# A change to a kernel

A Trainium2 kernel in Tile. Each change is traced through the code before it is run; then its result is given, and at the end why.

## The inputs

From the reference program:

~~~python
D_MODEL = 1024
BATCH = 1
SEQ = 2048
DEPTH = 1
D_PLE = 256
D_MIX = 2 * D_MODEL
ATT_HEADS = 16
ATT_KV_HEADS = 2
ATT_HEAD_DIM = 64
ATT_WIDTH = ATT_HEADS * ATT_HEAD_DIM
ATT_KV_WIDTH = ATT_KV_HEADS * ATT_HEAD_DIM
WINDOW = 128
BLOCK = 128
ROPE_DIM = ATT_HEAD_DIM // 4
ROPE_THETA = 500000.0
GLA_WIDTH = D_MIX - ATT_WIDTH
GLA_HEADS = 4
GLA_V_DIM = GLA_WIDTH // GLA_HEADS
GLA_K_DIM = GLA_V_DIM // 2
GLA_QK_WIDTH = GLA_HEADS * GLA_K_DIM
GLA_GATE_RANK = 16
GLA_GATE_NORMALIZER = 16.0
GLA_CHUNK = 64
EPS = 1e-6
SPLITS = (ATT_WIDTH, ATT_KV_WIDTH, ATT_KV_WIDTH,
          GLA_QK_WIDTH, GLA_QK_WIDTH, GLA_WIDTH,
          GLA_GATE_RANK,
          ATT_WIDTH, GLA_WIDTH)
D_IN_PROJ = sum(SPLITS)
kernel_name = 'hymba_swa_sink_gla_ple_block'
_first_inputs = setup_inputs
_drawn_inputs = setup_inputs
def setup_inputs(seed: int = 0) -> dict:
    key = jax.random.key(seed)
    ks = jax.random.split(key, 16)
    nrm = lambda k, shape, scale: jax.random.normal(k, shape, jnp.float32) * scale
    x = nrm(ks[0], (BATCH, SEQ, D_MODEL), 1.0)
    p = nrm(ks[1], (DEPTH, BATCH, SEQ, D_PLE), 1.0)
    positions = jnp.broadcast_to(jnp.arange(SEQ, dtype=jnp.int32), (BATCH, SEQ))
    return {
        'x': x,
        'p': p,
        'positions': positions,
        'norm_mix': 1.0 + nrm(ks[2], (DEPTH, D_MODEL), 0.02),
        'w_in': nrm(ks[3], (DEPTH, D_MODEL, D_IN_PROJ), D_MODEL ** -0.5),
        'attn_sinks': nrm(ks[4], (DEPTH, ATT_HEADS), 0.5),
        'w_gate_up': nrm(ks[5], (DEPTH, GLA_GATE_RANK, GLA_QK_WIDTH), GLA_GATE_RANK ** -0.5),
        'b_gate': nrm(ks[6], (DEPTH, GLA_QK_WIDTH), 0.1),
        'gla_norm': 1.0 + nrm(ks[7], (DEPTH, GLA_V_DIM), 0.02),
        'w_out': nrm(ks[8], (DEPTH, D_MIX, D_MODEL), D_MIX ** -0.5),
        'ple_norm': 1.0 + nrm(ks[9], (DEPTH, D_MODEL), 0.02),
        'w_ple_gate': nrm(ks[10], (DEPTH, D_MODEL, D_MODEL), D_MODEL ** -0.5),
        'w_ple_proj': nrm(ks[11], (DEPTH, D_PLE, D_MODEL), D_PLE ** -0.5),
        'final_norm': 1.0 + nrm(ks[12], (D_MODEL,), 0.02),
    }
def setup_inputs(seed=0):
    import zlib
    import numpy as np
    out = dict(_first_inputs(seed))
    spreads = {}
    factors = {'norm_mix': 3.774,
     'attn_sinks': 8.0,
     'b_gate': 3.459,
     'gla_norm': 7.882,
     'ple_norm': 8.0,
     'final_norm': 2.89}
    for name, (base, spread) in spreads.items():
        noise = np.random.default_rng([zlib.crc32(name.encode()), seed]).standard_normal(out[name].shape)
        drawn = base * np.exp(spread * noise) if base else spread * noise
        out[name] = __import__('jax').numpy.asarray(drawn.astype(out[name].dtype))
    for name, factor in factors.items():
        out[name] = (out[name] * factor).astype(out[name].dtype)
    return out
def setup_inputs(seed=0):
    import zlib
    import numpy as np
    out = dict(_drawn_inputs(seed))
    spreads = {}
    factors = {'attn_sinks': 25.338,
     'gla_norm': 8.595,
     'ple_norm': 200.0,
     'final_norm': 24.174,
     'p': 3.599,
     'w_ple_gate': 5.126,
     'w_ple_proj': 3.595}
    for name, (base, spread) in spreads.items():
        noise = np.random.default_rng([zlib.crc32(name.encode()), seed]).standard_normal(out[name].shape)
        drawn = base * np.exp(spread * noise) if base else spread * noise
        out[name] = __import__('jax').numpy.asarray(drawn.astype(out[name].dtype))
    for name, factor in factors.items():
        out[name] = (out[name] * factor).astype(out[name].dtype)
    return out
~~~

## The kernel

This version passes the check below. Parts that the changes do not touch are left out, as marked.

~~~python
import math
from contextlib import ExitStack
import numpy as np
import concourse.bass as bass
import concourse.tile as tile
from concourse import mybir
from concourse.masks import make_identity
from concourse._compat import with_exitstack
F32 = mybir.dt.float32
F32R = mybir.dt.float32r
BF16 = mybir.dt.bfloat16
I32 = mybir.dt.int32
# ... lines 13 to 16 left out
P = 128
S = 2048
D = 1024
KD = D // P
NT = S // P
HT = NT // 2
HTOK = HT * P
DPLE = 256
# ... lines 25 to 31 left out
SW = 272
@with_exitstack
def hybrid_block_kernel(
    ctx: ExitStack,
    tc: tile.TileContext,
    x, p_in, pos, norm_mix, w_in, sinks, w_gate_up, b_gate, gla_norm,
    w_out, ple_norm, w_ple_gate, w_ple_proj, final_norm, out,
):
    nc = tc.nc
    act, dve, pool, pe = nc.scalar, nc.vector, nc.gpsimd, nc.tensor
    PSUM = bass.MemoryType.PSUM
    dram = ctx.enter_context(tc.tile_pool(name="dram", bufs=1, space=bass.MemoryType.DRAM))
    yts = [dram.tile([P, 16, P], F32, name=f"yts{t}") for t in range(NT)]
    hs = [dram.tile([P, D], F32, name=f"hs{t}") for t in range(NT)]
    cp = ctx.enter_context(tc.tile_pool(name="cp", bufs=1))
    psum = ctx.enter_context(tc.tile_pool(name="psum", bufs=2, space=PSUM))
    def pt(tag, shape=(P, 512), dtype=F32, bufs=2):
        return psum.tile(list(shape), dtype, name=tag, tag=tag, bufs=bufs)
    identr = cp.tile([P, P], F32R, name="identr")
    ident = identr.bitcast(F32)
    with tc.tile_pool(name="idp", bufs=1) as idp:
# ... lines 53 to 55 left out
    def split(h, l, src, eng=None):
        act.activation(h, src, AF.Copy)
        (eng or dve).tensor_tensor(l, src, h, op=ALU.subtract)
    def rms_scale(ss, n):
        r = small.tile([P, 1], F32, name="rms", tag="rms", bufs=4)
        pool.tensor_scalar(r, ss, 1.0 / n, EPS, op0=ALU.mult, op1=ALU.add)
        pool.tensor_tensor(r, r, mhalf, op=ALU.pow)
        return r
    small = ctx.enter_context(tc.tile_pool(name="small", bufs=2))
# ... lines 65 to 67 left out
    act.activation(warm, mhalf, AF.Square)
    def gemm(ps, lhs_h, lhs_l, rhs_h, rhs_l, nk):
        for k in range(nk):
            pe.matmul(ps, lhs_h(k), rhs_h(k), start=(k == 0), stop=False)
            pe.matmul(ps, lhs_h(k), rhs_l(k), start=False, stop=False)
            pe.matmul(ps, lhs_l(k), rhs_h(k), start=False, stop=(k == nk - 1))
    p2p = {}
# ... lines 75 to 88 stand in the diff
        eng.tensor_tensor(o, i0, i1, op=ALU.add)
# ... lines 90 to 124 stand in the diff
        kvp = kvs.enter_context(tc.tile_pool(name="kvp", bufs=1, side="right"))
        rawp = p1.enter_context(tc.tile_pool(name="rawp", bufs=3))
        wps = [p1.enter_context(tc.tile_pool(name=f"wp{i}", bufs=1)) for i in range(2)]
        up = p1.enter_context(tc.tile_pool(name="up", bufs=1))
        c1 = p1.enter_context(tc.tile_pool(name="c1", bufs=1))
        wk = p1.enter_context(tc.tile_pool(name="wk", bufs=1))
        uth = up.tile([P, KD, HTOK], F32R, name="uth")
        utl = up.tile([P, KD, HTOK], F32R, name="utl")
# ... lines 133 to 137 left out
        dall = c1.tile([P, 4, NT, 2], F32, name="dall")
# ... lines 139 to 141 left out
        def w2(name, dtype=F32, shape=(P, 512)):
            return wk.tile(list(shape), dtype, name=name, tag="w2", bufs=6)
        def w4(name, dtype=F32, shape=(P, 1024)):
            return wk.tile(list(shape), dtype, name=name, tag="w4", bufs=4)
        def w1(name, dtype=F32, shape=(P, 256)):
            return wk.tile(list(shape), dtype, name=name, tag="w1", bufs=8)
# ... lines 148 to 156 left out
        csC = c1.tile([P, NT, 16], F32, name="csC")
        csS = c1.tile([P, NT, 16], F32, name="csS")
        def constants():
# ... lines 160 to 170 left out
            nc.sync.dma_start(sk, sinks.partition_broadcast(P))
            dve.tensor_scalar_mul(nsk, sk, -1.0)
            with nc.allow_non_contiguous_dma(reason="small"):
                nc.sync.dma_start(bg, b_gate.rearrange("(h p) -> p h", p=P))
            nc.sync.dma_start(gn, gla_norm.partition_broadcast(P))
# ... lines 176 to 181 left out
            for i in range(4):
                sl = slice(32 * i, 32 * i + 16)
                if i % 2 == 0:
                    act.activation(wup[sl, :], wu0[sl, :], AF.Copy)
                else:
                    act.activation(wu1[sl, :], wu0[sl, :], AF.Copy)
                    dve.tensor_tensor(wup[sl, :], wu0[sl, :], wu1[sl, :], op=ALU.subtract)
            pos_f = wk.tile([16, P], F32, name="pos_f", tag="w1", bufs=8)
            dve.tensor_copy(pos_f, pos_i)
            pp = pt("t")
            pe.transpose(pp[:, 0:16], pos_f, ident[0:16, 0:16])
            post = wk.tile([P, 16], F32, name="post", tag="w1", bufs=8)
            dve.tensor_copy(post, pp[:, 0:16])
            NF = 8
            ra_t = kvp.tile([P, 16, NT, NF], F32, name="ra_t", tag="pq", bufs=1)
            ki = w2("ki", I32, (P, NT, NF))
            if True:
# ... lines 199 to 202 left out
                dve.tensor_tensor(ang, fr, post.unsqueeze(2).broadcast_to([P, NT, NF]), op=ALU.mult)
                dve.tensor_scalar_mul(tmp, ang, 1.0 / (2 * math.pi))
# ... lines 205 to 210 left out
                dve.tensor_tensor(kl, kf, kh, op=ALU.subtract)
                c_1 = 6.28125
                c_2 = float(np.float32(round((2 * math.pi - c_1) * 2.0 ** 20) / 2.0 ** 20))
                c_3 = 2 * math.pi - c_1 - c_2
                dve.scalar_tensor_tensor(r, kh, -c_1, ang, op0=ALU.mult, op1=ALU.add)
                dve.scalar_tensor_tensor(r, kl, -c_1, r, op0=ALU.mult, op1=ALU.add)
                dve.scalar_tensor_tensor(r, kh, -c_2, r, op0=ALU.mult, op1=ALU.add)
                dve.scalar_tensor_tensor(r, kl, -c_2, r, op0=ALU.mult, op1=ALU.add)
                dve.scalar_tensor_tensor(r, kf, -c_3, r, op0=ALU.mult, op1=ALU.add)
                PI = float(np.nextafter(np.float32(math.pi), np.float32(0)))
# ... lines 221 to 224 left out
                dve.tensor_tensor(tmp, sh, sh, op=ALU.mult)
                for j in range(2):
                    dve.tensor_scalar(csC[:, :, 8 * j:8 * j + 8], tmp, -2.0, 1.0, op0=ALU.mult, op1=ALU.add)
                dve.tensor_scalar_mul(csS[:, :, 0:8], sn, -1.0)
                dve.tensor_copy(csS[:, :, 8:16], sn)
        def rope(q, nh, t):
            cb = csC[:, t, :].unsqueeze(1).broadcast_to([P, nh, 16])
            s0 = csS[:, t, 0:8].unsqueeze(1).broadcast_to([P, nh, 8])
            s1 = csS[:, t, 8:16].unsqueeze(1).broadcast_to([P, nh, 8])
            a = wk.tile([P, 4, 16], F32, name="ra", tag="ra", bufs=1)[:, 0:nh, :]
            b = wk.tile([P, 4, 16], F32, name="rb", tag="rb", bufs=1)[:, 0:nh, :]
            dve.tensor_tensor(a, q[:, :, 0:16], cb, op=ALU.mult)
            dve.tensor_tensor(b[:, :, 0:8], q[:, :, 8:16], s0, op=ALU.mult)
            dve.tensor_tensor(b[:, :, 8:16], q[:, :, 0:8], s1, op=ALU.mult)
# ... lines 239 to 259 stand in the diff
            gemm(ps[:, 0:n], lambda k: uth[:, k, ts_], lambda k: utl[:, k, ts_],
                 lambda k: w[0][:, k, c0:c0 + n], lambda k: w[1][:, k, c0:c0 + n], KD)
        def tr_gemm(ps, w, c0, q):
            ts_ = slice(q * 512, q * 512 + 512)
            gemm(ps, lambda k: w[0][:, k, c0:c0 + P], lambda k: w[1][:, k, c0:c0 + P],
                 lambda k: uth[:, k, ts_], lambda k: utl[:, k, ts_], KD)
        chains = []
        def tick():
            for c in list(chains):
                if next(c, True):
                    chains.remove(c)
        def spawn(c):
            chains.append(c)
        nm = c1.tile([P, D], F32, name="nm")
        xts = {}
        def u_load(half, lt):
            t = half * HT + lt
            if t not in xts:
                xts[t] = w4("xt")
                nc.sync.dma_start(xts[t], x[t * P:(t + 1) * P, :])
            return xts[t]
        def u_norm(half, lt):
            t = half * HT + lt
            xt = u_load(half, lt)
            junk = w2("junk", BF16, (P, 1024))
            ss = small.tile([P, 1], F32, name="ss", tag="ss", bufs=4)
            act.activation(junk, xt, AF.Square, accum_out=ss)
            rs = rms_scale(ss, D)
            xts[t] = (xt, rs)
        def u_scale(half, lt):
            xt, rs = xts[half * HT + lt]
            for sl in ((slice(0, 512), slice(512, 1024)) if half + lt == 0 else (slice(0, 1024),)):
                dve.scalar_tensor_tensor(xt[:, sl], xt[:, sl], rs, nm[:, sl], op0=ALU.mult, op1=ALU.mult)
        def u_tr(half, lt):
            xt, _ = xts.pop(half * HT + lt)
            for g in range(2):
                tp = pt("t")
                for j in range(4):
                    pe.transpose(tp[:, j * P:(j + 1) * P], xt[:, (4 * g + j) * P:(4 * g + j + 1) * P], ident)
                split(uth[:, 4 * g:4 * g + 4, lt * P:(lt + 1) * P],
                      utl[:, 4 * g:4 * g + 4, lt * P:(lt + 1) * P],
                      tp.rearrange("p (k n) -> p k n", k=4))
        vraw_prev = [None]
        def carry_kv():
            act.activation(kT[:, :, :, 0:P], kT[:, :, :, HT * P:(HT + 1) * P], AF.Copy)
            act.activation(vs[:, 0], vs[:, HT], AF.Copy)
        def section_a(half, lt, w):
            t = half * HT + lt
            ps = pt("acc")
            tok_gemm(ps, w, lt, 0, SW)
            ks = w1("ks", shape=(P, 2, 64))
            act.activation(ks, ps[:, 0:128].rearrange("p (h d) -> p h d", h=2), AF.Copy, scale=0.125)
# ... lines 312 to 315 left out
            yield
            rope(ks, 2, t)
            kst = w2("kst", F32R, (P, 2, 192))
            act.activation(kst[:, :, 0:64], ks, AF.Copy)
            pool.tensor_copy(kst[:, :, 128:192], kst[:, :, 0:64])
            dve.tensor_tensor(kst[:, :, 64:128], ks, kst[:, :, 0:64], op=ALU.subtract)
            split(vs[:, lt + 1, :, 0, :], vs[:, lt + 1, :, 1, :], vr, pool)
            if t > 0:
                dv = w1("dv", shape=(P, 2, 64))
                pool.tensor_tensor(dv, vr, vraw_prev[0], op=ALU.subtract)
# ... lines 326 to 336 left out
            tp = pt("t", dtype=F32R)
# ... lines 338 to 353 left out
        def att_tile(half, g, wq, lt, szas):
# ... lines 355 to 364 left out
            tp = pt("t", dtype=F32R)
# ... lines 366 to 397 left out
            tp = pt("t")
# ... lines 399 to 457 left out
        def v_block(wv, vt, lt):
            if lt % 4 == 0:
                vt[lt // 4] = w4("v", shape=(P, 4, 256))
            ps = pt("acc")
            tok_gemm(ps, wv, lt, 0, 256)
            act.activation(vt[lt // 4][:, lt % 4, :], ps[:, 0:256], AF.Copy)
# ... lines 464 to 467 left out
        def gla_prep(lt, qks, vt):
# ... lines 469 to 471 left out
            tp = pt("t")
            pe.transpose(tp[:, P:256], ki, ident)
            pe.matmul(tp[:, 0:P], ki, qd, start=True, stop=True)
            kt = w1("kt", F32R, (P, 2, P))
            split(kt[:, 0], kt[:, 1], tp[:, P:256])
            at = w1("at", F32R, (P, 2, P))
            atf = wk.tile([P, P], F32, name="atf", tag="atf", bufs=2)
            dve.tensor_tensor(atf, tp[:, 0:P], pmask, op=ALU.mult)
            split(at[:, 0], at[:, 1], atf, pool)
            qq = w1("qq", F32R, (P, 2, P))
            split(qq[:, 0], qq[:, 1], qd, pool)
            vv = w2("vv", F32R, (P, 2, 256))
            split(vv[:, 0], vv[:, 1], vt[lt // 4][:, l2, :])
            return kt, at, qq, vv
        def gla_tile(half, h, wz, lt, ops):
            t = half * HT + lt
            if t > 0:
                sd = w1("sd")
                dve.tensor_scalar(sd, st[:, h, :], dall[:, h, t - 1, 1:2], dall[:, h, t, 0:1],
                                  op0=ALU.mult, op1=ALU.mult)
                sh = w2("sh", F32R, (P, 2, 256))
                split(sh[:, 0], sh[:, 1], sd)
            yield
            kt, at, qq, vv = ops[lt]
            ps = pt("acc")
# ... lines 497 to 499 left out
            dve.scalar_tensor_tensor(m, m, 1.0, ps[:, 0:256], op0=ALU.add, op1=ALU.mult)
            pool.tensor_tensor(m, m, gn, op=ALU.mult)
            pk = pt("o")
# ... lines 503 to 507 left out
            po = pt("o")
# ... lines 509 to 512 left out
            ss = small.tile([P, 1], F32, name="ss", tag="ss", bufs=4)
            act.activation(y, po[:, 0:256], AF.Square, accum_out=ss)
            rs = rms_scale(ss, 256)
            dve.scalar_tensor_tensor(y, po[:, 0:256], rs, m, op0=ALU.mult, op1=ALU.mult)
            yield
            yield
            tq = pt("t")
            for j in range(2):
                pe.transpose(tq[:, j * P:(j + 1) * P], y[:, j * P:(j + 1) * P], ident)
            oy = w1("oyg", shape=(P, 2, P))
            act.activation(oy, tq[:, 0:256].rearrange("p (a n) -> p a n", a=2), AF.Copy)
            nc.sync.dma_start(yts[t][:, 8 + 2 * h:10 + 2 * h, :], oy)
        def run_chain(c):
# ... lines 526 to 531 stand in the diff
        nc.sync.dma_start(nm, norm_mix.partition_broadcast(P))
        pos_i = wk.tile([16, P], I32, name="pos_i", tag="w1", bufs=8)
        nc.sync.dma_start(pos_i, pos.rearrange("(t p) -> t p", p=P))
        u_load(0, 1)
# ... lines 536 to 542 left out
        u_scale(0, 2)
        u_tr(0, 1)
        def qk_weights(i):
            return load_w([(C_GQ + 128 * i, 128), (C_GK + 128 * i, 128)])
# ... lines 547 to 552 stand in the diff
                if half + s_ + 3 < HT:
                    u_norm(half, half + s_ + 3)
                    u_scale(half, half + s_ + 3)
                if half + s_ + 2 < HT:
                    u_tr(half, half + s_ + 2)
                if s_ < HT:
                    a = section_a(half, s_, wA)
                    next(a)
                    if half == 0 and s_ == 0:
                        constants()
                    tick()
                    spawn(a)
                if s_ == HT - 1:
                    wqk = qk_weights(0)
                if s_ == HT:
                    gla_gates(half, 0, 0, gates)
                if s_ >= LAG:
                    v_block(wv, vt, s_ - LAG)
                    tick()
            for i in range(4):
                if i > 0:
# ... lines 574 to 576 left out
                    for lt in range(HT):
                        if lt == 4:
                            gla_gates(half, i, 0, gates)
                        v_block(wv, vt, lt)
# ... lines 581 to 591 stand in the diff
                    for j in range(2):
                        qk_block(wqk, qks, gates, sub, j)
                        tick()
                qk_sub(0)
# ... lines 596 to 621 left out
                            za_block(wz, szas, j // 2, j % 2)
                            tick()
                        else:
                            run_chain(att_tile(half, g, wq, j, szas))
# ... lines 626 to 727 stand in the diff
                for j in range(2):
                    y = x2("y")
                    nc.sync.dma_start(y, yts[t + i][:, KD * ps_ + 4 * j:KD * ps_ + 4 * j + 4, :])
                    A.append(y)
            return A
        def load_x(ps_, t):
# ... lines 734 to 755 stand in the diff
                    act.activation(q[2 * i + n], q[2 * i + n], AF.Copy, scale=rs)
# ... lines 757 to 763 stand in the diff
                        dve.tensor_tensor(o, tp.rearrange("p (k n) -> p k n", k=4),
                                          pn[:, 4 * n:4 * n + 4].unsqueeze(2).broadcast_to([P, 4, P]), op=ALU.mult)
                        nc.sync.dma_start(hts[t + i][:, 4 * n:4 * n + 4, :], o)
            return transposes
        def load_h(t):
            A = []
            for i in range(2):
                for n in range(2):
                    y = x2("hT")
                    nc.sync.dma_start(y, hts[t + i][:, 4 * n:4 * n + 4, :])
# ... lines 774 to 793 stand in the diff
                split(pT[:, 0], pT[:, 1], tp[:, 0:256].rearrange("p (k n) -> p k n", k=2))
                pTs.append(pT)
            return pTs
        def proj(pT, pp=None):
# ... lines 798 to 912 stand in the diff
    import concourse.bacc as _bacc
    import concourse.tile as _tile
    from concourse import mybir as _mybir
    from concourse.bass_utils import run_bass_kernel_spmd as _run
    shapes = {"x": (S, D), "p": (S, DPLE), "positions": (S,), "norm_mix": (D,), "w_in": (D, DIN),
              "attn_sinks": (16,), "w_gate_up": (16, 512), "b_gate": (512,), "gla_norm": (256,),
              "w_out": (2 * D, D), "ple_norm": (D,), "w_ple_gate": (D, D), "w_ple_proj": (DPLE, D),
              "final_norm": (D,)}
    nc = _bacc.Bacc("TRN2", target_bir_lowering=False, num_devices=1)
    arrays, args = {}, []
    for name in _INS:
        a = np.ascontiguousarray(inputs[name]).reshape(shapes[name])
        arrays[f"in_{name}"] = a
        args.append(nc.dram_tensor(f"in_{name}", a.shape, _mybir.dt.from_np(a.dtype), kind="ExternalInput").ap())
    args.append(nc.dram_tensor("out_0", (S, D), _mybir.dt.float32, kind="ExternalOutput").ap())
# ... lines 928 to 930 left out
    return np.asarray(r.results[0]["out_0"]).reshape(1, S, D)
~~~

## The check

Each version is built for the chip and then run in the instruction-level simulator with its race detector on. The run must end, and the outputs must be finite and agree with the reference within bounds. A version can fail by a data race, a semaphore race, a deadlock, NaN or inf, wrong values, a read of memory that it has not written, or a refusal by the build. The simulator fills memory that was never written with NaN and refuses most reads of bytes that still belong to an earlier tile. Tile gives a tile its slot at its first write; tiles of one tag take their slots in the order in which the code first writes them, while other ready work may be reordered; a deadlock over slots is found when the kernel is built.

## Change 1, to the kernel above

~~~diff
--- before.py
+++ after.py
@@ -75,14 +75,11 @@
     NS = [slice(0, 512), slice(512, 1024)]
     hts = [dram.tile([P, KD, P], F32, name=f"hts{t}") for t in range(NT)]
     hp = [dram.tile([P, D], F32, name=f"hp{t}") for t in range(NT)]
-    def x4(name, shape=(P, D), dtype=F32, left=False):
-        if left:
-            return p2p["xpl"].tile(list(shape), dtype, name=name, tag="x4l", bufs=2)
-        return p2p["xpr"].tile(list(shape), dtype, name=name, tag="x4r", bufs=3)
+    tds = [dram.tile([P, 7, 2, 4, 512], F32, name=f"td{i}") for i in range(3)]
     def x2(name, shape=(P, 4, P), dtype=F32):
-        return p2p["xpb"].tile(list(shape), dtype, name=name, tag="x2", bufs=24)
-    def f2(name, shape=(P, 512), dtype=F32):
-        return p2p["fp"].tile(list(shape), dtype, name=name, tag="f2", bufs=8)
+        return p2p["xpb"].tile(list(shape), dtype, name=name, tag="x2", bufs=17)
+    def x2b(name, shape=(P, 512), dtype=F32):
+        return p2p["xpb"].tile(list(shape), dtype, name=name, tag="x2b", bufs=10)
     def diff(eng, o, i0, i1):
         eng.tensor_tensor(o, i0, i1, op=ALU.subtract)
     def add(eng, o, i0, i1):
@@ -90,35 +87,14 @@
     pn = small.tile([P, KD], F32, name="pn", tag="pn", bufs=1)
     with nc.allow_non_contiguous_dma(reason="small"):
         nc.sync.dma_start(pn, ple_norm.rearrange("(k p) -> p k", p=P))
-    def t_prep(src, k, out):
-        first = k == 0
-        raw = []
-        for kk in (k, k + 4):
-            r = x4("raw2", left=k % 2 == 1)
-            nc.sync.dma_start(r, src[kk * P:(kk + 1) * P, :])
-            raw.append(r)
-        r0, r1 = raw
-        pool_ = p2p["tpr" if first else "tpb"]
-        th, tl = [pool_.tile([P, 7, 512], F32R, name=f"t{c}", tag="T", bufs=2 if first else 6) for c in "hl"]
-        tm = x4("tm", (P, 2, 512))
-        out.append((th, tl))
-        yield
-        diff(dve, tm[:, 0], r0[:, NS[1]], r0[:, NS[0]])
-        split(th[:, 0], tl[:, 0], r0[:, NS[0]], dve)
-        yield
-        split(th[:, 1:3], tl[:, 1:3], r1.rearrange("p (a n) -> p a n", a=2), pool)
-        yield
-        split(th[:, 4], tl[:, 4], tm[:, 0], dve)
-        diff(dve, tm[:, 1], r1[:, NS[1]], tm[:, 0])
-        yield
-        split(th[:, 5], tl[:, 5], tm[:, 1], dve)
-        diff(dve, tm[:, 0], r1[:, NS[0]], tm[:, 1])
-        yield
-        diff(dve, tm[:, 1], r1[:, NS[1]], r0[:, NS[1]])
-        split(th[:, 6], tl[:, 6], tm[:, 1], pool)
-        yield
-        split(th[:, 3], tl[:, 3], tm[:, 0], pool)
-        yield
+    ORDER = (0, 4, 1, 6, 5, 2, 3)
+    srcs = [w_out[0:D, :], w_out[D:2 * D, :], w_ple_gate]
+    def load_T(ps_, which, T):
+        for i in which:
+            T[i] = p2p["tpr" if i in ORDER[:2] else "tpb"].tile(
+                [P, 2, 4, 512], F32R, name=f"T{i}", tag="T", bufs=2 if i in ORDER[:2] else 5)
+            for k in range(4):
+                nc.sync.dma_start(T[i][:, :, k, :].bitcast(F32), tds[ps_][:, i, :, k, :])
     p2r = ctx.enter_context(ExitStack())
     with ExitStack() as p1:
         kvs = p1.enter_context(ExitStack())
@@ -239,21 +215,34 @@
             dve.tensor_tensor(q[:, :, 0:16], a, b, op=ALU.add)
         w_v = w_in.rearrange("(k p) c -> p k c", p=P)
         slot = [0]
+        wds = {}
         def load_w(cols, fast=False):
             n = sum(c[1] for c in cols)
             wp = wps[slot[0] % 2]
             slot[0] += 1
             wh = wp.tile([P, KD, SW], F32R, name="wh", tag="wh")
             wl = wp.tile([P, KD, SW], F32R, name="wl", tag="wl")
+            key = tuple(cols)
+            saved = wds.get(key)
+            if saved is None:
+                wds[key] = dram.tile([P, 2, KD, n], F32, name=f"wd{len(wds)}")
             for k0 in range(0, KD, 2):
+                ks_ = slice(k0, k0 + 2)
+                if saved is not None:
+                    nc.sync.dma_start(wh[:, ks_, 0:n].bitcast(F32), saved[:, 0, ks_, :])
+                    nc.sync.dma_start(wl[:, ks_, 0:n].bitcast(F32), saved[:, 1, ks_, :])
+                    continue
                 raw = rawp.tile([P, 2, SW], F32, name="raw", tag="raw")
                 o = 0
                 for c0, m in cols:
-                    nc.sync.dma_start(raw[:, :, o:o + m], w_v[:, k0:k0 + 2, c0:c0 + m])
+                    nc.sync.dma_start(raw[:, :, o:o + m], w_v[:, ks_, c0:c0 + m])
                     o += m
-                act.activation(wh[:, k0:k0 + 2, 0:n], raw[:, :, 0:n], AF.Copy)
+                act.activation(wh[:, ks_, 0:n], raw[:, :, 0:n], AF.Copy)
                 eng = dve if fast and k0 % 4 == 0 else pool
-                eng.tensor_tensor(wl[:, k0:k0 + 2, 0:n], raw[:, :, 0:n], wh[:, k0:k0 + 2, 0:n], op=ALU.subtract)
+                eng.tensor_tensor(wl[:, ks_, 0:n], raw[:, :, 0:n], wh[:, ks_, 0:n], op=ALU.subtract)
+            if saved is None:
+                for i, part in enumerate((wh, wl)):
+                    nc.sync.dma_start(wds[key][:, i], part[:, :, 0:n].bitcast(F32))
             return wh, wl
         def tok_gemm(ps, w, lt, c0, n):
             ts_ = slice(lt * P, lt * P + P)
@@ -526,6 +515,35 @@
             next(c)
             tick()
             spawn(c)
+        def right_operands():
+            units = [(ps_, k, c) for ps_ in range(3) for k in range(4) for c in range(4)]
+            def piece(name, dtype=F32):
+                return rawp.tile([P, 2 * SW], dtype, name=name, tag="raw")[:, 0:512].rearrange("p (b n) -> p b n", b=4)
+            def load(ps_, k, c):
+                r = piece("rb")
+                for i, (kk, a) in enumerate(((0, 1), (0, 0), (1, 0), (1, 1))):
+                    nc.sync.dma_start(r[:, i], srcs[ps_][(k + 4 * kk) * P:(k + 4 * kk + 1) * P,
+                                                         512 * a + c * P:512 * a + c * P + P])
+                return r
+            r = load(*units[0])
+            yield
+            for n, (ps_, k, c) in enumerate(units):
+                tm = piece("tm")
+                diff(dve, tm[:, 1], r[:, 0], r[:, 1])
+                diff(dve, tm[:, 2], r[:, 3], tm[:, 1])
+                diff(dve, tm[:, 0], r[:, 2], tm[:, 2])
+                diff(dve, tm[:, 3], r[:, 3], r[:, 0])
+                for src, i0, m in ((r[:, 1:4], 0, 3), (tm, 3, 4)):
+                    h = piece("th", F32R)[:, 0:m]
+                    act.activation(h, src, AF.Copy)
+                    pool.tensor_tensor(src.bitcast(F32R), src, h, op=ALU.subtract)
+                    for j, part in enumerate((h.bitcast(F32), src)):
+                        nc.sync.dma_start(tds[ps_][:, i0:i0 + m, j, k, c * P:(c + 1) * P], part)
+                    if i0 == 0:
+                        yield
+                if n + 1 < len(units):
+                    r = load(*units[n + 1])
+                yield
         A_COLS = [(C_AK, 256), (C_GL, 16)]
         LAG = 1
         u_load(0, 0)
@@ -547,6 +565,7 @@
         for half in range(2):
             if half > 0:
                 carry_kv()
+                spawn(right_operands())
             wv = load_w([(C_GV, 256)])
             vt, gates = {}, {}
             for s_ in range(HT + LAG):
@@ -581,11 +600,9 @@
                         tick()
                 if half == 1 and i == 3:
                     kvs.close()
-                    for name in ("tpr", "xpr"):
-                        p2p[name] = p2r.enter_context(
-                            tc.tile_pool(name=name, bufs=1, side="right", reuse_waits="tile"))
-                    T0 = []
-                    spawn(t_prep(w_out[0:D, :], 0, T0))
+                    p2p["tpr"] = p2r.enter_context(tc.tile_pool(name="tpr", bufs=1, side="right", reuse_waits="tile"))
+                    T = [None] * 7
+                    load_T(0, ORDER[:2], T)
                 wz = load_w([(C_ZG + 256 * i, 256)])
                 qks = {}
                 def qk_sub(sub):
@@ -626,102 +643,52 @@
         while chains:
             tick()
     with ExitStack() as p2:
-        for name in ("xpl", "xpb", "tpb", "fp", "fs"):
+        for name in ("xpb", "tpb", "fs"):
             p2p[name] = p2.enter_context(tc.tile_pool(name=name, bufs=1, reuse_waits="tile"))
         fs = p2p["fs"]
-        def combos(A, gs=(0, 1)):
-            C = [[None] * 7 for _ in gs]
-            B = [[a[:, 2 * g:2 * g + 2, :] for a in A] for g in gs]
-            ss = [fs.tile([P, 2, P], F32, name="s", tag="fs", bufs=2) for g in gs]
-            def operand(i, j, src, eng):
-                C[j][i] = x2(f"c{i}", (P, 2, 2, P), F32R)
-                split(C[j][i][:, 0], C[j][i][:, 1], src, eng)
-            for step in range(7):
-                for j, s in enumerate(ss):
-                    a11, a12, a21, a22 = B[j]
-                    if step == 0:
-                        operand(0, j, a11, dve)
-                        add(dve, s, a21, a22)
-                        diff(pool, a21, a11, a21)
-                    elif step == 1:
-                        operand(1, j, a12, pool)
-                    elif step == 2:
-                        operand(4, j, s, dve)
-                        diff(dve, s, s, a11)
-                    elif step == 3:
-                        operand(5, j, s, dve)
-                    elif step == 4:
-                        diff(dve, s, a12, s)
-                        operand(2, j, s, dve)
-                    elif step == 5:
-                        operand(6, j, a21, pool)
+        load_T(0, ORDER[2:], T)
+        def combos(As):
+            Cs = [[None] * 7 for _ in As]
+            ss = [x2("s1") for _ in As]
+            for i in ORDER:
+                for C, (a11, a12, a21, a22), s_ in zip(Cs, As, ss):
+                    if i == 4:
+                        add(dve, s_, a21, a22)
+                    elif i == 6:
+                        diff(dve, a21, a11, a21)
+                    elif i == 5:
+                        diff(dve, s_, s_, a11)
+                    elif i == 2:
+                        diff(dve, s_, a12, s_)
+                    src = {0: a11, 4: s_, 1: a12, 6: a21, 5: s_, 2: s_, 3: a22}[i]
+                    C[i] = p2p["xpb"].tile([P, 2, 4, P], F32R, name=f"c{i}", tag="c", bufs=8)
+                    split(C[i][:, 0], C[i][:, 1], src)
+            return Cs
+        def prod(ps, C, T, i, sl=slice(0, 512), first=True):
+            t, c = T[i], C[i]
+            more = not first
+            for k in range(4):
+                pe.matmul(ps, c[:, 0, k, :], t[:, 0, k, sl], start=(first and k == 0), stop=False, skip_group_check=more)
+                pe.matmul(ps, c[:, 0, k, :], t[:, 1, k, sl], start=False, stop=False, skip_group_check=more)
+                pe.matmul(ps, c[:, 1, k, :], t[:, 0, k, sl], start=False, stop=(k == 3), skip_group_check=more)
+        def products(Cs, T, after, last=None):
+            banks = [{} for _ in Cs]
+            two = len(Cs) > 1
+            for i in ORDER:
+                if i == 6 and two:
+                    sw = psum.tile([P, 2, 512], F32, name="sw", tag="s", bufs=1)
+                for n, C in enumerate(Cs):
+                    if i == 3 and last:
+                        last(n, C)
+                        continue
+                    below = {1: 0, 2: 4, 3: 6}.get(i)
+                    if below is None:
+                        ps = sw[:, n] if i == 6 and two else pt("acc" if i in (0, 6) or two and i == 5 else "o")
                     else:
-                        operand(3, j, a22, pool)
-            return C
-        def prod(ps, C, T, i, k, sl=slice(0, 512)):
-            th, tl = T[k]
-            c = C[k // 2][i]
-            j = k % 2
-            pe.matmul(ps, c[:, 0, j, :], th[:, i, sl], start=(k == 0), stop=False)
-            pe.matmul(ps, c[:, 0, j, :], tl[:, i, sl], start=False, stop=False)
-            pe.matmul(ps, c[:, 1, j, :], th[:, i, sl], start=False, stop=(k == 3))
-        def products(C, T, q, wide, fresh, hook=None, halves=False):
-            q11, q12, q21, q22 = q
-            order = (0, 1, 5, 4, 2, 6, 3) if fresh else (0, 5, 6, 4, 1, 2, 3)
-            if wide:
-                sw = psum.tile([P, 2, 512], F32, name="sw", tag="s", bufs=1)
-                bank = [pt("acc"), pt("acc"), pt("o"), pt("o"), sw[:, 0], sw[:, 1], pt("t")]
-                bank = dict(zip(order, bank))
-                for k in range(4):
-                    for i in order if k == 3 else (0, 1, 4, 5, 2, 6, 3):
-                        prod(bank[i], C, T, i, k)
-                def get(i):
-                    return bank[i]
-            else:
-                def get(i):
-                    ps = pt(("acc", "o")[order.index(i) % 2])
-                    for k in range(4):
-                        prod(ps, C, T, i, k)
-                    return ps
-            if fresh:
-                act.activation(q11, get(0), AF.Copy)
-                ps = get(1)
-                add(dve, q21, q11, get(5))
-                add(dve, q11, q11, ps)
-                add(dve, q22, q21, get(4))
-                hook(0)
-                add(dve, q12, q22, get(2))
-                hook(1)
-                ps = get(6)
-                add(dve, q22, q22, ps)
-                add(dve, q21, q21, ps)
-                hook(2)
-                if halves:
-                    for sl, tag in ((slice(0, 256), "acc"), (slice(256, 512), "o")):
-                        ps = pt(tag)
-                        for k in range(4):
-                            prod(ps[:, 0:256], C, T, 3, k, sl)
-                        add(dve, q21[:, sl], q21[:, sl], ps[:, 0:256])
-                else:
-                    add(dve, q21, q21, get(3))
-                hook(3)
-                return
-            p1, u, v = f2("p1"), f2("u"), f2("v")
-            act.activation(p1, get(0), AF.Copy)
-            add(pool, q11, q11, p1)
-            add(dve, u, p1, get(5))
-            add(pool, q12, q12, u)
-            add(dve, v, u, get(6))
-            add(pool, q22, q22, v)
-            add(pool, q21, q21, v)
-            if hook:
-                hook()
-            ps = get(4)
-            add(dve, q12, q12, ps)
-            add(dve, q22, q22, ps)
-            add(dve, q11, q11, get(1))
-            add(dve, q12, q12, get(2))
-            add(dve, q21, q21, get(3))
+                        ps = banks[n][below]
+                    prod(ps, C, T, i, first=below is None)
+                    banks[n][i] = ps
+                    after(i, n, ps)
         def load_y(ps_, t):
             A = []
             for i in range(2):
@@ -734,22 +701,46 @@
             q = []
             for i in range(2):
                 for ns in NS:
-                    xt = x2("xt2", (P, 512))
+                    xt = x2b("xt2")
                     nc.sync.dma_start(xt, hp[t + i][:, ns] if ps_ else x[(t + i) * P:(t + i + 1) * P, ns])
                     q.append(xt)
             return q
-        def out_pair(ps_, t, C, q, T, wide, hook):
-            products(C, T, q, wide, False, hook)
-            for i in range(2):
-                for n in range(2):
-                    nc.sync.dma_start((hs if ps_ else hp)[t + i][:, NS[n]], q[2 * i + n])
+        def out_block(ps_, prs, Cs, qs, T, posts):
+            us = [x2("u", (P, 512)) for _ in prs]
+            dst = (hp, hs)[ps_]
+            def store(n, i, j):
+                nc.sync.dma_start(dst[2 * prs[n] + i][:, NS[j]], qs[n][2 * i + j])
+            def after(i, n, ps):
+                q11, q12, q21, q22 = qs[n]
+                u = us[n]
+                if i == 0:
+                    act.activation(u, ps, AF.Copy)
+                elif i in (4, 6):
+                    add(dve, q22, q22, ps)
+                elif i == 1:
+                    add(dve, q11, q11, ps)
+                    store(n, 0, 0)
+                elif i == 5:
+                    add(dve, u, u, ps)
+                    add(dve, q12, q12, u)
+                    add(dve, q22, q22, u)
+                    store(n, 1, 1)
+                    add(dve, q21, q21, u)
+                elif i == 2:
+                    add(dve, q12, q12, ps)
+                    store(n, 0, 1)
+                elif i == 3:
+                    add(dve, q21, q21, ps)
+                    store(n, 1, 0)
+                if i in (1, 6) and n == 0 and posts:
+                    posts.pop(0)()
+            products(Cs, T, after)
         def norm_pair(t, q):
-            hT = [f2("hTo", (P, 4, P)) for _ in q]
             for i in range(2):
                 ss = small.tile([P, 2], F32, name="ssh", tag="ssh", bufs=4)
                 for n in range(2):
-                    act.activation(hT[2 * i + n].rearrange("p k n -> p (k n)"), q[2 * i + n], AF.Square,
-                                   accum_out=ss[:, n:n + 1])
+                    junk = fs.tile([P, 512], BF16, name="junk", tag="junk", bufs=1)
+                    act.activation(junk, q[2 * i + n], AF.Square, accum_out=ss[:, n:n + 1])
                 pool.tensor_tensor(ss[:, 0:1], ss[:, 0:1], ss[:, 1:2], op=ALU.add)
                 rs = rms_scale(ss[:, 0:1], D)
                 for n in range(2):
@@ -757,7 +748,7 @@
             def transposes():
                 for i in range(2):
                     for n in range(2):
-                        o = hT[2 * i + n]
+                        o = x2("hTo", (P, 4, P))
                         tp = pt("t")
                         for j in range(4):
                             pe.transpose(tp[:, j * P:(j + 1) * P], q[2 * i + n][:, j * P:(j + 1) * P], ident)
@@ -774,20 +765,19 @@
                     A.append(y)
             return A
         def load_r(t):
-            pTs = load_p(t)
             hr = []
             for i in range(2):
                 for ns in NS:
                     h = x2("hr", (P, 512))
                     nc.sync.dma_start(h, hs[t + i][:, ns])
                     hr.append(h)
-            return hr, pTs
+            return hr
         def load_p(t):
             pi = x2("pi", (P, 2, DPLE))
             nc.sync.dma_start(pi, p_in[t * P:(t + 2) * P, :].rearrange("(i p) c -> p i c", p=P))
             pTs = []
             for i in range(2):
-                pT = fs.tile([P, 2, 2, P], F32R, name="pT", tag="pT", bufs=3)
+                pT = fs.tile([P, 2, 2, P], F32R, name="pT", tag="pT", bufs=2)
                 tp = pt("t")
                 for j in range(2):
                     pe.transpose(tp[:, j * P:(j + 1) * P], pi[:, i, j * P:(j + 1) * P], ident)
@@ -798,115 +788,139 @@
             if pp is None:
                 pp = psum.tile([P, 2, 512], F32, name="pp", tag="s", bufs=1)
                 pp = [pp[:, 0], pp[:, 1]]
-            for ps, ns in zip(pp, NS):
+            for n, ps in enumerate(pp):
                 for k in range(2):
-                    pe.matmul(ps, pT[:, 0, k, :], wq_[k][0][:, ns], start=(k == 0), stop=False)
-                    pe.matmul(ps, pT[:, 0, k, :], wq_[k][1][:, ns], start=False, stop=False)
-                    pe.matmul(ps, pT[:, 1, k, :], wq_[k][0][:, ns], start=False, stop=(k == 1))
+                    pe.matmul(ps, pT[:, 0, k, :], wq_[k][n][0], start=(k == 0), stop=False)
+                    pe.matmul(ps, pT[:, 0, k, :], wq_[k][n][1], start=False, stop=False)
+                    pe.matmul(ps, pT[:, 1, k, :], wq_[k][n][0], start=False, stop=(k == 1))
             return pp
-        def gate_pair(t, C, hr, pTs, T, wide, fn, post):
-            q = [f2(f"q{i}") for i in range(4)]
-            last = t + 2 == NT
-            pps = {}
-            sums = [small.tile([P, 3], F32, name="s2", tag="s2", bufs=4) for _ in range(2)]
-            def gated(i, n, sl=slice(0, 512), c=None):
-                o = q[2 * i + n][:, sl]
-                c = n if c is None else c
+        def gate_block(prs, Cs, T, posts):
+            two = len(prs) > 1
+            last = prs[-1] == NP - 1
+            qs = [[x2(f"q{i}", (P, 512)) for i in range(4)] for _ in prs]
+            hrs, pTs = {}, {}
+            def gated(n, i, j, pps, sums, sl=slice(0, 512), c=None):
+                o = qs[n][2 * i + j][:, sl]
+                c = j if c is None else c
                 act.activation(o, o, AF.Sigmoid)
-                dve.tensor_tensor(o, o, pps[i][n][:, sl], op=ALU.mult)
-                add(dve if last else pool, o, o, hr[2 * i + n][:, sl])
+                dve.tensor_tensor(o, o, pps[j][:, sl], op=ALU.mult)
+                add(dve if last else pool, o, o, hrs[n][2 * i + j][:, sl])
                 junk = fs.tile([P, 512], BF16, name="junk", tag="junk", bufs=1)
-                act.activation(junk[:, sl], o, AF.Square, accum_out=sums[i][:, c:c + 1])
-            def finish(i):
-                s2 = sums[i]
+                act.activation(junk[:, sl], o, AF.Square, accum_out=sums[:, c:c + 1])
+            def finish(n, i, s2):
                 add(dve, s2[:, 0:1], s2[:, 0:1], s2[:, 1:2])
                 if i and last:
                     add(dve, s2[:, 0:1], s2[:, 0:1], s2[:, 2:3])
                 rs2 = rms_scale(s2[:, 0:1], D)
-                for n, ns in enumerate(NS):
-                    o = q[2 * i + n]
+                t = 2 * prs[n] + i
+                for j, ns in enumerate(NS):
+                    o = qs[n][2 * i + j]
                     if last and not i:
                         act.activation(o, o, AF.Copy, scale=rs2)
-                        pool.tensor_tensor(o, o, fn[:, ns], op=ALU.mult)
+                        pool.tensor_tensor(o, o, fn[j], op=ALU.mult)
                     else:
-                        dve.scalar_tensor_tensor(o, o, rs2, fn[:, ns], op0=ALU.mult, op1=ALU.mult)
-                    nc.sync.dma_start(out[(t + i) * P:(t + i + 1) * P, ns], o)
-            def hook(step):
-                if step == 0:
-                    if post:
-                        post()
-                    pps[0] = proj(pTs[0])
+                        dve.scalar_tensor_tensor(o, o, rs2, fn[j], op0=ALU.mult, op1=ALU.mult)
+                    nc.sync.dma_start(out[t * P:(t + 1) * P, ns], o)
+            def sums():
+                return small.tile([P, 3], F32, name="s2", tag="s2", bufs=4)
+            def banks():
+                return [pt("t"), pt("t")] if two else None
+            def after(i, n, ps):
+                q11, q12, q21, q22 = qs[n]
+                if i == 0:
+                    act.activation(q21, ps, AF.Copy)
+                elif i == 4:
+                    act.activation(q22, ps, AF.Copy)
+                elif i == 1:
+                    act.activation(q11, ps, AF.Copy)
+                elif i == 6:
+                    add(dve, q22, q22, ps)
+                elif i == 5:
+                    add(dve, q21, q21, ps)
+                    add(dve, q22, q22, q21)
+                elif i == 2:
+                    add(dve, q12, q21, ps)
+                    s2 = sums()
+                    pps = proj(pTs[n][0], banks())
+                    gated(n, 0, 0, pps, s2)
+                    gated(n, 0, 1, pps, s2)
                     if last:
-                        pps[1] = proj(pTs[1], [pt("t"), pt("t")])
-                elif step == 1:
-                    gated(0, 0)
-                    gated(0, 1)
-                    if not last:
-                        finish(0)
-                elif step == 2:
-                    if last:
-                        gated(1, 1)
-                elif last:
-                    gated(1, 0, slice(0, 256))
-                    gated(1, 0, slice(256, 512), 2)
-                    finish(0)
-                    finish(1)
-                else:
-                    pps[1] = proj(pTs[1])
-                    gated(1, 1)
-                    gated(1, 0)
-                    finish(1)
-            products(C, T, q, wide, True, hook, last)
+                        state["s"] = s2
+                        state["p"] = proj(pTs[n][1], [pt("t"), pt("t")])
+                        state["s1"] = sums()
+                        gated(n, 1, 1, state["p"], state["s1"])
+                    else:
+                        finish(n, 0, s2)
+                elif i == 3:
+                    add(dve, q21, q21, ps)
+                    s2 = sums()
+                    pps = proj(pTs[n][1], banks())
+                    gated(n, 1, 1, pps, s2)
+                    gated(n, 1, 0, pps, s2)
+                    finish(n, 1, s2)
+                if i in (1, 6) and n == 0 and posts:
+                    posts.pop(0)()
+                    if not posts and two:
+                        load_wq()
+                if i == (5 if two else 6):
+                    pTs[n] = load_p(2 * prs[n])
+                    hrs[n] = load_r(2 * prs[n])
+            state = {}
+            def halves(n, C):
+                q21 = qs[n][2]
+                b6 = state["b6"]
+                add(dve, q21, q21, b6)
+                for sl, tag in ((slice(0, 256), "acc"), (slice(256, 512), "o")):
+                    ps = pt(tag)
+                    prod(ps[:, 0:256], C, T, 3, sl)
+                    add(dve, q21[:, sl], q21[:, sl], ps[:, 0:256])
+                gated(n, 1, 0, state["p"], state["s1"], slice(0, 256))
+                gated(n, 1, 0, state["p"], state["s1"], slice(256, 512), 2)
+                finish(n, 0, state["s"])
+                finish(n, 1, state["s1"])
+            def after_last(i, n, ps):
+                if i == 6:
+                    state["b6"] = ps
+                after(i, n, ps)
+            products(Cs, T, after_last if last else after, halves if last else None)
         NP = NT // 2
-        srcs = [w_out[0:D, :], w_out[D:2 * D, :], w_ple_gate]
-        def drain(g):
-            for _ in g:
-                pass
-        def turn(src, A, T):
-            if not T:
-                drain(t_prep(src, 0, T))
-            C = combos(A, (0,))
-            drain(t_prep(src, 1, T))
-            drain(t_prep(src, 2, T))
-            C += combos(A, (1,))
-            drain(t_prep(src, 3, T))
-            return T, C
-        T, C = turn(srcs[0], load_y(0, 0), T0)
-        q = load_x(0, 0)
-        post = None
-        for ps_ in range(2):
-            for pr in range(NP):
-                if pr < NP - 1:
-                    A = load_y(ps_, 2 * pr + 2)
-                    Cn = combos(A) if pr < NP - 2 else combos(A, (0,)) + combos(A, (1,))
-                    qn = load_x(ps_, 2 * pr + 2)
-                elif ps_ == 0:
-                    Tn, Cn = turn(srcs[1], load_y(1, 0), [])
-                    qn = load_x(1, 0)
-                else:
-                    Tn, Cn = turn(srcs[2], load_h(0), [])
-                out_pair(ps_, 2 * pr, C, q, T, pr in (0, NP - 1), post)
-                post = norm_pair(2 * pr, q) if ps_ else None
-                C, q = Cn, qn
-            T = Tn
-        rest = load_r(0)
-        fn = x4("fn", left=True)
-        nc.sync.dma_start(fn, final_norm.partition_broadcast(P))
-        wq_ = []
-        for k in range(2):
-            hl = [x4(f"wp{c}", dtype=F32R, left=(k == 0 and c == "h")) for c in "hl"]
-            for ns in NS:
-                raw = x2("raw3", (P, 512))
-                nc.sync.dma_start(raw, w_ple_proj[k * P:(k + 1) * P, ns])
-                split(hl[0][:, ns], hl[1][:, ns], raw, dve)
-            wq_.append(hl)
-        for pr in range(NP):
-            if pr < NP - 1:
-                Cn = combos(load_h(2 * pr + 2))
-                rn = load_r(2 * pr + 2)
-            gate_pair(2 * pr, C, *rest, T, pr == 0, fn, post)
-            post = None
-            C, rest = Cn, rn
+        wq_, fn = [], []
+        def load_wq():
+            for n, ns in enumerate(NS):
+                fn.append(x2b(f"fn{n}"))
+                nc.sync.dma_start(fn[n], final_norm[ns].partition_broadcast(P))
+            for k in range(2):
+                wq_.append([])
+                for ns in NS:
+                    hl = [x2b(f"wp{c}", dtype=F32R) for c in "hl"]
+                    raw = x2("raw3", (P, 512))
+                    nc.sync.dma_start(raw, w_ple_proj[k * P:(k + 1) * P, ns])
+                    split(hl[0], hl[1], raw, dve)
+                    wq_[k].append(hl)
+        pairs = [(0, 1), (2,), (3,), (4,), (5,), (6, 7)]
+        blocks = [(ps_, prs) for ps_ in range(2) for prs in pairs]
+        blocks += [(2, (0, 1))] + [(2, (pr,)) for pr in range(2, NP)]
+        def left(ps_, prs):
+            return combos([load_h(2 * pr) if ps_ == 2 else load_y(ps_, 2 * pr) for pr in prs])
+        def residual(ps_, prs):
+            return [load_x(ps_, 2 * pr) for pr in prs] if ps_ < 2 else None
+        Cs, qs = left(*blocks[0]), residual(*blocks[0])
+        posts = []
+        for n, (ps_, prs) in enumerate(blocks):
+            Tn = T
+            if n + 1 < len(blocks):
+                nxt = blocks[n + 1]
+                if nxt[0] > ps_:
+                    Tn = [None] * 7
+                    load_T(nxt[0], ORDER, Tn)
+                Csn, qsn = left(*nxt), residual(*nxt)
+            if ps_ < 2:
+                out_block(ps_, prs, Cs, qs, T, posts)
+            else:
+                gate_block(prs, Cs, T, posts)
+            if ps_ == 1:
+                posts = [norm_pair(2 * pr, q) for pr, q in zip(prs, qs)]
+            Cs, qs, T = Csn, qsn, Tn
 _INS = ["x", "p", "positions", "norm_mix", "w_in", "attn_sinks", "w_gate_up", "b_gate", "gla_norm",
         "w_out", "ple_norm", "w_ple_gate", "w_ple_proj", "final_norm"]
 def kernel(**inputs):
~~~

### Trace

1. Hunks in order.
- Helpers: `x4`/`f2` go; `tds` (3 DRAM tiles), `x2` bufs 17 and `x2b` bufs 10 come in. `t_prep` is replaced by `load_T` (tag `T`, 2 slots in tpr, 5 in tpb).
- `load_w`: split weights are stored to `wds` and reloaded in half 1.
- `right_operands`: a chain on rawp's tag `raw` (3 slots) that writes `tds`.
- Half 1 spawns it; i == 3 opens tpr and loads T[0] and T[4].
- Phase 2: `combos` (tag `c`, 8), `prod`, `products` over one or two pairs with shared banks, `out_block`, `norm_pair`.
- `load_r` no longer calls `load_p`; tag `pT` goes from 3 to 2 slots; `proj` takes split weights; `gate_block`, `load_wq` and the block list are new.

2. Do the new right operands match the old indices? `r[:,0]`=B12, `r[:,1]`=B11, `r[:,2]`=B21, `r[:,3]`=B22. Then tm1=B12-B11, tm2=B22-tm1, tm0=B21-tm2, tm3=B22-B12. The writes give 0,1,2 = B11,B21,B22 and 3..6 = tm0..tm3. The old code held B21-T2 at 3, T1 at 4, T2 at 5 and B22-B12 at 6. They are equal.

3. Who writes `tds[0]` before `load_T(0, ORDER[:2], T)`? Sixteen units need about 33 advances. Half 1 gives roughly 16 ticks in the s_ loop, then eight or so per v_block loop and more from `qk_sub` and `run_chain` for i = 0, 1, 2. The count passes 33 well before i == 3. `while chains: tick()` would drain any rest while rawp is still open, before the remaining loads.

4. Tag `raw` has 3 slots: r, tm, th, then the second th. The second th needs r or the first th gone; both had their last use (the stores for i0 == 0) earlier in code. No `raw` of load_w falls between them: in half 1 its weights are reloaded from `wds`. No cycle. A piece is 512 of 544 floats, in bounds.

5. Is `pool.tensor_tensor(src.bitcast(F32R), src, h, ...)` legal? All operands are in SBUF and the write is elementwise in place, on a part of the tile that ACT has read by then. `T` and `wh` are filled by DMA through a `bitcast(F32)` view, so neither side has a different dtype and no cast is asked of the SP queue. Whether a builder check wants an F32R producer is something the Trainium skill does not say; the bytes are already rounded.

6. Left combinations, in order 0,4,1,6,5,2,3: s=a21+a22, a21=a11-a21, s=s-a11, s=a12-s. a21 changes only after its sum was taken. The shapes [P,2,4,P] agree with `c[:, 0, k, :]`.

7. Bank sharing through `below`: 1 onto 0, 2 onto 4, 3 onto 6, with start=False. The Trainium skill's PSUM page says a matmul without `first_mm` adds where the bit is set, and that engine reads leave the bits alone. Each bank is held until its second product, so no other start clears it. Sums: q11=P0+P1; q22=P4+P6+P0+P5; q12=P0+P5+P4+P2; q21=P0+P5+P6+P3. All are right, and `gate_block` gives the same sums.

8. PSUM space: acc 2, o 2, t 2, s one tile of two banks: 8 banks. Two pairs: 0 takes acc,acc; 4 takes o,o; 6 takes sw; 5 takes acc,acc after 1 freed them. Legal.

9. SBUF space in phase 2, in bytes: tpr 32768, x2 34816, x2b 20480, c 32768, tpb 81920, pT 4096, junk 1024; sum 207872. The old pools were xpr 12288, tpr 28672, xpl 8192, xpb 49152, tpb 86016, fp 16384, fs 9216; sum 209920. The new sum is smaller, with cp and small as before apart from tiny tiles.

10. Tag `pT` now has 2 slots. How many are live in the first gate block, (2, (0, 1))? There `two` is true, so `if i == (5 if two else 6)` calls `load_p(2 * prs[n])` for n=0 and then for n=1, both within i = 5. Each call makes two tiles: pT1, pT2 for pair 0, pT3, pT4 for pair 1. pT1 is last read by `proj(pTs[n][0], banks())` at i = 2, n = 0, and pT2 at i = 3, n = 0. So pT3's first write waits for the projection of i = 2. Taken alone that might be served by reordering; what that projection needs has to be followed.

11. It writes into `banks()`, which for two pairs is `[pt("t"), pt("t")]`. Order of tag `t` (2 slots) from i = 5: tpA, tpB (pair 0), tpC, tpD (pair 1), then bank E and bank F.
- tpA and tpB are freed after the splits into pT1 and pT2.
- tpC is written by the transposes of pair 1; its reader is the split into pT3, which waits for pT1's release.
- tpD is written likewise; its reader is the split into pT4, which waits behind pT3 for a slot of tag `pT`.
- Bank E comes after tpC and tpD in the tag, whose two slots they hold. It waits for one of them.
- pT1's release waits for the matmuls into bank E.

The cycle is: bank E, tpC or tpD, pT3 or pT4, pT1 or pT2, the projection, bank E.

12. Can reordering escape? Tiles of one tag are first written in code order, so E cannot precede tpC and tpD, nor can pT3 be bypassed. The posts' transposes in tag `t` come at i = 1 and 6, before tpA, and hold nothing. The `s` tag is not an option, since sw holds it and `banks()` is not None. No schedule leaves the cycle.

13. Remaining places. Single gate blocks call `load_p` once, two pT tiles, and project into tag `s`, but for the last block's second projection, which goes into two `t` banks: fine. The last block's `halves` takes acc and o after their earlier holders are done. Tag `x2` in the double gate block is tight (six q, eight hr and the next block's remaining left tiles come to about 17), but the product of i = 2 frees a `c` slot and lets those go. The out blocks use no pT.

14. Weighing: arithmetic, bank sharing and space hold. The first double gate block needs four pT tiles in two slots while the two transpose banks that fill the later pair are the banks the earlier pair's projection needs. The cycle exists on every schedule and would be found when the kernel is built. The forecast is a deadlock, with an F32R or bitcast refusal by the builder as the smaller alternative.

Verdict before the run: it deadlocks (chance of passing: 4 in 100).

### Result

The version deadlocked.

~~~text
DeadlockException: Deadlock detected!
Tile t_20733 (needed by I-20735, InstMatmult from kernel.py::793) is waiting for a slot of tag 't' (without tag= or offset=, a tile's tag is its name) of pool 'psum' (bufs=2); all of that tag's slots are held by t_20700, t_20706.
Tile pT_20699 (needed by I-20703, InstActivation from kernel.py::57) is waiting for a slot of tag 'pT' (without tag= or offset=, a tile's tag is its name) of pool 'fs' (bufs=2); all of that tag's slots are held by pT_20662, pT_20668.
Tile hT_20905 (needed by I-20906, InstDMACopy from kernel.py::764) is waiting for a slot of tag 'x2' of pool 'xpb' (bufs=17); all of that tag's slots are held by hT_20903, hr_20674, hr_20676, hr_20678, hr_20680, hr_20711, hr_20713, hr_20715, hr_20717, q0_20436, q0_20440, q1_20437, q1_20441, q2_20438, q2_20442, q3_20439, q3_20443.
Tile acc_21161 (needed by I-21162, InstMatmult from kernel.py::671) is waiting for a slot of tag 'acc' (without tag= or offset=, a tile's tag is its name) of pool 'psum' (bufs=2); all of that tag's slots are held by acc_20941, acc_20982.
If the tiles on a line above must be live at the same time, raise bufs= for their tag or give some of them another tag.
  line 942, in kernel: with _tile.TileContext(nc, schedule_with_timeline_sim=True) as tc:
~~~

## Why change 1 failed

Another version passed the same check. Against the failing version (the hunks that bear on the fault; one other is left out):

~~~diff
--- before.py
+++ after.py
@@ -766,24 +766,20 @@
             return A
         def load_r(t):
             hr = []
-            for i in range(2):
-                for ns in NS:
-                    h = x2("hr", (P, 512))
-                    nc.sync.dma_start(h, hs[t + i][:, ns])
-                    hr.append(h)
+            for ns in NS:
+                h = x2("hr", (P, 512))
+                nc.sync.dma_start(h, hs[t][:, ns])
+                hr.append(h)
             return hr
         def load_p(t):
-            pi = x2("pi", (P, 2, DPLE))
-            nc.sync.dma_start(pi, p_in[t * P:(t + 2) * P, :].rearrange("(i p) c -> p i c", p=P))
-            pTs = []
-            for i in range(2):
-                pT = fs.tile([P, 2, 2, P], F32R, name="pT", tag="pT", bufs=2)
-                tp = pt("t")
-                for j in range(2):
-                    pe.transpose(tp[:, j * P:(j + 1) * P], pi[:, i, j * P:(j + 1) * P], ident)
-                split(pT[:, 0], pT[:, 1], tp[:, 0:256].rearrange("p (k n) -> p k n", k=2))
-                pTs.append(pT)
-            return pTs
+            pi = x2("pi", (P, DPLE))
+            nc.sync.dma_start(pi, p_in[t * P:(t + 1) * P, :])
+            pT = fs.tile([P, 2, 2, P], F32R, name="pT", tag="pT", bufs=2)
+            tp = pt("t")
+            for j in range(2):
+                pe.transpose(tp[:, j * P:(j + 1) * P], pi[:, j * P:(j + 1) * P], ident)
+            split(pT[:, 0], pT[:, 1], tp[:, 0:256].rearrange("p (k n) -> p k n", k=2))
+            return pT
         def proj(pT, pp=None):
             if pp is None:
                 pp = psum.tile([P, 2, 512], F32, name="pp", tag="s", bufs=1)
@@ -841,12 +837,12 @@
                 elif i == 2:
                     add(dve, q12, q21, ps)
                     s2 = sums()
-                    pps = proj(pTs[n][0], banks())
+                    pps = proj(pTs[n, 0], banks())
                     gated(n, 0, 0, pps, s2)
                     gated(n, 0, 1, pps, s2)
                     if last:
                         state["s"] = s2
-                        state["p"] = proj(pTs[n][1], [pt("t"), pt("t")])
+                        state["p"] = proj(pTs[n, 1], [pt("t"), pt("t")])
                         state["s1"] = sums()
                         gated(n, 1, 1, state["p"], state["s1"])
                     else:
@@ -854,7 +850,7 @@
                 elif i == 3:
                     add(dve, q21, q21, ps)
                     s2 = sums()
-                    pps = proj(pTs[n][1], banks())
+                    pps = proj(pTs[n, 1], banks())
                     gated(n, 1, 1, pps, s2)
                     gated(n, 1, 0, pps, s2)
                     finish(n, 1, s2)
@@ -863,8 +859,12 @@
                     if not posts and two:
                         load_wq()
                 if i == (5 if two else 6):
-                    pTs[n] = load_p(2 * prs[n])
-                    hrs[n] = load_r(2 * prs[n])
+                    for h in range(1 if two else 2):
+                        pTs[n, h] = load_p(2 * prs[n] + h)
+                        hrs[n, h] = load_r(2 * prs[n] + h)
+                if i == 2 and two:
+                    pTs[n, 1] = load_p(2 * prs[n] + 1)
+                    hrs[n, 1] = load_r(2 * prs[n] + 1)
             state = {}
             def halves(n, C):
                 q21 = qs[n][2]
~~~

In the first gate block, `(2, (0, 1))`, `two` is true. At i == 5 `pTs[n] = load_p(2 * prs[n])` runs for both pairs, and each call makes two `pT` tiles. That is four tiles in `bufs=2`, while the first reader is `proj(pTs[n][0], banks())` at i == 2, into `[pt("t"), pt("t")]`.

The message shows the same ring. The later pair's transposes, t_20700 and t_20706, hold both `t` slots and wait to be split. The split into pT_20699 waits for pT_20662 or pT_20668. pT_20662 is released only by the projection, whose bank t_20733 waits for a `t` slot, and pT_20668 only by the later projection at i == 3, whose banks come after t_20733 in the tag. Tag order puts t_20733 behind the two transposes, so no reordering escapes; this deciding rule comes from the checker's stated rules and is confirmed by the message. The `x2` line (8 `q`, 8 `hr`, 1 `hT`, all 17) and the `acc` line are likely consequences.

The repair makes `load_p` produce one tile. At i == 5 it loads only row tile 0 of each pair (`range(1 if two else 2)`). Under `if i == 2 and two:` it loads tile 1 after `proj(pTs[n, 0], banks())` has been issued. At most two `pT` are then needed at once, and a transpose no longer stands ahead of the projection that frees its target. This cures the cycle.

On a chip. The build stops while the instructions are being ordered, so no program exists and nothing reaches a chip.

The trace in hindsight. Steps 10 to 12 decided it: four `pT` tiles in two slots, and the pair-1 transposes ahead of the projection banks in tag `t`. The message names exactly those holders.

Step 13 is false in "six q": `qs` makes four per pair, so eight, and the held list shows 8 `q` + 8 `hr` + 1 `hT` = 17. Its clause that the i = 2 product "lets those go" is not contradicted: the one `hT` held, hT_20903, is numbered after t_20733 and so belongs to a later load, and no tile of the left operands loaded before the `q` tiles is in the list. The tag stood full, likely only behind the ring.

Step 3 leaned on left-out loops for its tick total. The passing version keeps the `tds` producer, the F32R bitcast writes of step 5, the bank sharing of step 7 and the space of step 9, and it passed, so those doubts are settled for the check.

To carry over. When a change processes two blocks together and prefetches operands through a transposing PSUM tag, count the operand tiles made before their first reader against `bufs`, and check whether that reader's own output tile comes later in the same PSUM tag as the transposes.
